# A change to a kernel

A Trainium2 kernel in Tile. Each change is traced through the code before it is run; then its result is given, and at the end why.

## The inputs

From the reference program:

~~~python
D_MODEL = 1024
BATCH = 1
SEQ = 256
DEPTH = 1
N_META = 16
BLOCK_Q = 128
EPS = 1e-6
MLA_HEADS = 8
MLA_Q_RANK = 256
MLA_KV_RANK = 256
MLA_NOPE_DIM = 64
MLA_ROPE_DIM = 32
MLA_V_DIM = 64
MLA_QK_DIM = MLA_NOPE_DIM + MLA_ROPE_DIM
ROPE_THETA = 10000.0
DIFF_HEADS = 4
DIFF_HEAD_DIM = 64
DIFF_V_DIM = 2 * DIFF_HEAD_DIM
DIFF_QK_WIDTH = DIFF_HEADS * 2 * DIFF_HEAD_DIM
DIFF_V_WIDTH = DIFF_HEADS * DIFF_V_DIM
NUM_BUCKETS = 32
MAX_DISTANCE = 128
_S1 = MLA_Q_RANK
_S2 = _S1 + MLA_KV_RANK
_S3 = _S2 + MLA_ROPE_DIM
_S4 = _S3 + DIFF_QK_WIDTH
_S5 = _S4 + DIFF_QK_WIDTH
IN_WIDTH = _S5 + DIFF_V_WIDTH
IN_SPLITS = (_S1, _S2, _S3, _S4, _S5)
MIX_WIDTH = MLA_HEADS * MLA_V_DIM + DIFF_V_WIDTH
PEER_HEADS = 8
PEER_N_KEYS = 128
PEER_N_EXPERTS = PEER_N_KEYS * PEER_N_KEYS
PEER_TOPK = 16
PEER_QUERY_DIM = 256
PEER_SUBKEY_DIM = PEER_QUERY_DIM // 2
PEER_CHUNK = 128
MEM_LEN = 256
HEAD_DIM = 64
CONV_CH = D_MODEL // 4
MOBA_WIDTH = D_MODEL // 2
GLA_WIDTH = D_MODEL // 4
def setup_inputs(seed=0):
    out = dict(first_inputs(seed))
    for name, value in second_inputs(seed + 1).items():
        if name != "x":
            out[name + "_2"] = value
    return out
def setup_inputs(seed=0):
    import zlib
    import numpy as np
    out = dict(_drawn_inputs(seed))
    spreads = {}
    factors = {'mla_q_norm': 5.27,
     'mla_kv_norm': 4.521,
     'mla_qk_norm_q': 5.222,
     'mla_qk_norm_k': 5.171,
     'sc_conv_b_2': 6.914,
     'gla_b_gate_2': 8.0,
     'gla_norm_g_2': 4.787,
     'norm_xattn_g_2': 8.0,
     'norm_mem_g_2': 8.0,
     'ffn_conv_b_2': 27.752,
     'norm_ffn_g_2': 8.0}
    for name, (base, spread) in spreads.items():
        noise = np.random.default_rng([zlib.crc32(name.encode()), seed]).standard_normal(out[name].shape)
        drawn = base * np.exp(spread * noise) if base else spread * noise
        out[name] = __import__('jax').numpy.asarray(drawn.astype(out[name].dtype))
    for name, factor in factors.items():
        out[name] = (out[name] * factor).astype(out[name].dtype)
    return out
~~~

## The kernel

This version passes the check below. Parts that the changes do not touch are left out, as marked.

~~~python
import math
from contextlib import ExitStack
import numpy as np
import concourse.bass as bass
import concourse.tile as tile
from concourse import mybir
F32 = mybir.dt.float32
F32R = mybir.dt.float32r
F16 = mybir.dt.float16
U32 = mybir.dt.uint32
AF = mybir.ActivationFunctionType
OP = mybir.AluOpType
AX = mybir.AxisListType
TABLED = (AF.Exp, AF.Sqrt, AF.Gelu, AF.Silu, AF.Ln)
EPS = 1e-6
P = 128
NM = 16
T = 256
S = NM + T
D = 1024
KD = D // P
NEG = -1e30
FF = 2752
NF = 22
WHOLE = P * (NF - 1)
NSLOT = 90
WARM = 24
ORDER = "K C b C dk C dk k k k dk dk k v b k v q k v q dk dk dq q dq q dq dk dk dq q q dq m dq m m dq m V m m V m V m L V D D D D a a a a"
FEEDS = {"C": ("cq", (0, 1)), "dk": ("dk", (0, 1, 2, 3)), "dq": ("dq", (0, 1, 2, 3)), "k": ("ukn", (0,)), "v": ("uv", (0,)),
# ... lines 30 to 33 left out
BIAS = [30, 0, -60, -200]
MAKERS = {"ckv": "dd", "kr": "a", "cq": "aa", "dk": "aaaa", "dq": "daaa", "ukn": "a", "uv": "a", "uq": "da", "dv": "ddaa",
          "woa": "aaaa", "wob": "aaaa", "xk": "aa", "glr": "a", "gk": "a", "gq": "a", "mk": "aaaa", "mq": "aaaa",
          "mv": "aaaa", "gv": "aa", "go": "da", "cc": "aa", "ch": "aa", "cb": "aa", "wob2": "aaaa", "woa2": "aaaa",
          "xq": "aa", "xv": "aa", "xo": "da", "ua": "a", "ug": "a", "um": "a", "dn": "a"}
AREA = {"s1": 16384, "s2": 6656, "s3": 6656}
def _plan():
    g = []
    def add(name, n, first=0):
        g.extend((name, i) for i in range(first, first + n))
    def steps(order):
        seen = {}
        for t in order.split():
            name, at = FEEDS.get(t, (t, ()))
            if seen.get(t, 0) in at:
                add(name, 1, at.index(seen.get(t, 0)))
            seen[t] = seen.get(t, 0) + 1
# ... lines 51 to 66 left out
def _ffn():
    g = []
    for f in range(NF - 1):
        g += [("ua", f), ("ug", f)]
        if f == 1:
            g.append(("um", NF - 1))
        if f == 5:
            g.append(("dn", NF - 1))
        if f > 1:
            g.append(("dn", f - 2))
    return g + [("dn", NF - 3), ("dn", NF - 2)]
FFN = _ffn()
PLAN = _plan()
def _stat(w):
    k, m = w.shape
    b = w.reshape(k // P, P, m // P, P).transpose(2, 0, 1, 3).reshape(-1, 8, P, P)
    return b.transpose(0, 2, 1, 3)
def _mov(w):
    k, n = w.shape
    j = 1024 // n
    return w.reshape(k // (P * j), j, P, n).transpose(0, 2, 1, 3)
_SWAP = np.concatenate([np.arange(16, 32), np.arange(0, 16)])
def _pad_cols(w, n):
    return np.concatenate([w, np.zeros((w.shape[0], n - w.shape[1]), w.dtype)], 1)
def _units(i):
# ... lines 92 to 105 left out
    dn = i["ffn_w_down_2"][0]
    dn = np.concatenate([dn, np.zeros((NF * P - FF, D), dn.dtype)], 0)
    c = np.ascontiguousarray
    return {
# ... lines 110 to 114 left out
        "wq": _stat(i["peer_w_query"][0]),
        "u": i["peer_u"][0].reshape(P, P, KD, P).transpose(0, 3, 2, 1),
        "v": i["peer_v"][0].reshape(P, P, KD, P),
        "mk": _stat(w2[:, 1280:1792]), "mq": _stat(w2[:, 768:1280]), "mv": _mov(w2[:, 1792:2304]),
        "gq": _stat(w2[:, 2304:2432]), "gk": _stat(w2[:, 2432:2560]), "gv": _mov(w2[:, 2560:2816]),
# ... lines 120 to 122 left out
        "ua": _stat(up[:, :WHOLE]), "ug": _stat(up[:, FF:FF + WHOLE]),
        "um": [None] * (NF - 1) + [_stat(np.concatenate([up[:, WHOLE:FF], up[:, FF + WHOLE:]], 1))[0]],
        "dn": dn.reshape(NF, P, KD, P),
    }
def _cols(v):
    return np.ascontiguousarray(np.reshape(v, (-1, P)).T)
def _vec_list(i):
    def pad(v):
        return np.concatenate([v, np.zeros(P - v.size, v.dtype)])[:, None]
    def halves(v):
        v = np.asarray(v).reshape(-1, 2, FF)
        z = np.zeros((v.shape[0], 2, NF * P - FF), v.dtype)
        z[:, 0] = v[:, 1, WHOLE:]
        return np.concatenate([_cols(np.concatenate([v, z], 2)[a]) for a in range(v.shape[0])], 1)
# ... lines 137 to 160 left out
VEC = {}
_o = 0
for _n, _w in (("attn", 8), ("ffn", 8), ("qn", 2), ("kvn", 2), ("gqn", 1), ("gkn", 1), ("gqr", 1), ("gkr", 1),
               ("dqn", 1), ("dkn", 1), ("subln", 1), ("lamq", 2), ("lamk", 2), ("relb", 4), ("mem", 8), ("mix", 8),
               ("xat", 8), ("ffn2", 8), ("fin", 8), ("scw", 6), ("scb", 2), ("gb", 1), ("gng", 1), ("wg", P),
               ("fcw", 6 * NF), ("fcb", 2 * NF)):
    VEC[_n] = (_o, _w)
    _o += _w
NVEC = _o
def _bucket(d):
    n = np.maximum(d, 0)
    nf = np.maximum(n, 1).astype(np.float32)
    large = 16 + (np.log(nf / np.float32(16)) / np.float32(math.log(8.0)) * np.float32(16)).astype(np.int32)
    return np.where(n < 16, n, np.minimum(large, 31))
NR = 400
def _consts():
# ... lines 177 to 186 left out
    c["iota"] = np.tile(p.astype(f), (P, 1))
# ... lines 188 to 201 left out
    e["far"] = np.tile(np.where(d >= 0, 0.0, NEG).astype(f), (P, 1))
# ... lines 203 to 205 left out
CST, EAR = {}, {}
# ... lines 207 to 211 left out
NEAR = sum(n for _, n in EAR.values())
def _feat(x):
    return np.ascontiguousarray(x.T.reshape(KD, P, -1).transpose(1, 0, 2))
def pack(i):
    u = _units(i)
# ... lines 217 to 221 left out
    return {
# ... lines 223 to 228 left out
        "ear": np.concatenate(list(e.values()) + [np.tile(np.reshape(i["final_norm_g_2"], (1, D)), (P, 1))], 1),
# ... lines 230 to 232 left out
    def __init__(self, t, view, box, shape, chain, dt):
        self.t, self.view, self.box, self.shape, self.chain, self.dt = t, view, box, tuple(shape), chain, dt
    def _of(self, view):
        off = view.__array_interface__["data"][0] - self.t.base
        p0, f0 = divmod(off, self.t.free)
        f1 = f0 + 1 + sum((n - 1) * s for n, s in zip(view.shape[1:], view.strides[1:]))
        return (p0, p0 + view.shape[0], f0, f1)
    def __getitem__(self, idx):
        if self.view is not None:
            v = self.view[idx]
            return _Ref(self.t, v, self._of(v), v.shape, self.chain + (("i", idx),), self.dt)
        s = np.broadcast_to(np.zeros(1, np.int8), self.shape)[idx].shape
        return _Ref(self.t, None, self.box, s, self.chain + (("i", idx),), self.dt)
    def bitcast(self, dt):
        return _Ref(self.t, self.view, self.box, self.shape, self.chain + (("b", dt),), dt)
    def to_broadcast(self, shape):
        return _Ref(self.t, None, self.box, shape, self.chain + (("t", tuple(shape)),), self.dt)
    def rearrange(self, pattern, shape, **kw):
        return _Ref(self.t, None, self.box, shape, self.chain + (("r", pattern, kw),), self.dt)
    def via(self, fn, shape):
        return _Ref(self.t, None, self.box, shape, self.chain + (("f", fn),), self.dt)
# ... lines 254 to 269 left out
    def __init__(self, shape, dt, tag, name):
        keep = np.empty(shape, np.int8)
        self.keep, self.tag, self.name = keep, tag, name
        self.base = keep.__array_interface__["data"][0]
        self.free = int(np.prod(shape[1:]))
        self.tile, self.uses, self.log, self.seq, self.last = None, 0, [], None, None
        self.held = {}
        _Ref.__init__(self, self, keep, (0, shape[0], 0, self.free), shape, (), dt)
# ... lines 278 to 280 left out
TICK, FILL = 10240.0 / 3, 3060.0
AHEAD, PART = 80, 1.0
SINGLE = ("max", "max_index", "match_replace", "reduce_sum", "reduce_max", "tensor_reduce", "reciprocal", "memset")
EARLY = {}
LAG = {"pe": 0.0, "v": 125.0, "s": 143.0, "g": 130.0, "q": 0.0}
CROSS = {"pe": 200.0, "v": 145.0, "s": 150.0, "g": 200.0, "q": 200.0}
class _Engine:
    def __init__(self, flow, name):
        self._flow, self._name = flow, name
    def __getattr__(self, meth):
        return lambda *a, **k: self._flow.op(self._name, meth, a, k)
class Flow:
    def __init__(self, tc, nc):
        self.tc, self.nc = tc, nc
        self.ops, self.tags, self.order = [], {}, {}
        self.bias, self.window, self.psum, self.hold = 0, 60, (), ()
        for n in ("pe", "v", "s", "g", "q"):
            setattr(self, n, _Engine(self, n))
        self.real = {"pe": nc.tensor, "v": nc.vector, "s": nc.scalar, "g": nc.gpsimd, "q": nc.sync}
    def tag(self, tag, pool, bufs):
        self.tags[tag] = (pool, bufs)
        self.order[tag] = []
    def tile(self, shape, dt, tag, name=None):
        t = _Tile(shape, dt, tag, name or tag)
        return t
    def op(self, eng, meth, args, kw):
        o = _Op()
        o.eng, o.meth, o.args, o.kw = eng, meth, args, kw
        o.n = len(self.ops)
        o.prio = o.n + self.bias
        outs = [kw["out"] if "out" in kw else args[0]]
        if kw.get("accum_out") is not None:
# ... lines 313 to 338 left out
    def _track(self, o, a, write, deps):
        p0, p1, f0, f1 = a.box
        keep = []
        for e in a.t.log:
            (b0, b1, g0, g1), w, m = e
            if (write or w) and b0 < p1 and p0 < b1 and g0 < f1 and f0 < g1:
                if m != o.n:
                    deps.add(m)
# ... lines 347 to 351 left out
    def _cost(self, o):
        def free(a):
            return int(np.prod(a.shape[1:]))
# ... lines 355 to 367 left out
        if o.eng == "pe":
# ... lines 369 to 371 left out
            else:
                rhs = args[2]
                m = free(rhs)
                if rhs.dt == F32:
                    o.cost = max(220.0, 4 * m / 2.4 + 5.0)
                    if m < P or rhs.shape[0] < 32:
                        o.cost = 360.0 if rhs.shape[0] < 32 else 250.0
                else:
# ... lines 380 to 382 left out
        elif o.eng == "v":
# ... lines 384 to 393 left out
            tensors = sum(isinstance(a, _Ref) and free(a) > 1 for a in refs) - 1
            o.both = not ps and (tensors > 1 or f < 1) and o.meth not in SINGLE
            if o.meth in ("max", "max_index", "match_replace", "tensor_reduce", "reduce_max", "reduce_sum"):
                src = kw.get("in_", kw.get("in_values", args[1] if len(args) > 1 else None))
# ... lines 398 to 407 left out
    def schedule(self):
# ... lines 409 to 432 left out
        def outrun(o, c):
            for u, (prio, at) in soon[o.eng].items():
                if prio + AHEAD < c[0] and now < at < now + PART * o.cost and fits(ops[u]):
                    return True
            return False
# ... lines 438 to 440 left out
        def fits(o):
            need = {}
            for t in o.tiles:
                for e, end in t.held.items():
                    if e != o.eng and end > now:
                        return False
                if id(t) not in alive:
                    k = need.get(t.tag, 0)
                    if t.seq != nxt[t.tag] + k or busy[t.tag] + k >= self.tags[t.tag][1]:
                        return False
                    need[t.tag] = k + 1
            return True
# ... lines 453 to 455 left out
        while done < len(ops):
            progress = False
            for e in self.real:
                if clock[e] > now or not ready[e]:
                    continue
                aside, pick, best = [], None, None
                tries = 0
                while ready[e] and tries < 400:
                    c = heapq.heappop(ready[e])
                    tries += 1
                    o = ops[c[1]]
                    if not fits(o) or o.cost > 250.0 and e != "q" and outrun(o, c) or o.both and shared["g"] > now:
                        aside.append(c)
                        continue
# ... lines 470 to 563 left out
    def emit(self):
        def real(a):
            return a.real() if isinstance(a, _Ref) else a
        order = self.schedule()
        left = {}
        with self.tc.manual_schedule():
            for o in order:
                for t in o.tiles:
                    if t.tile is None:
                        pool, bufs = self.tags[t.tag]
                        t.tile = pool.tile(list(t.keep.shape), t.dt, name=t.name, tag=t.tag, bufs=bufs)
                f = getattr(self.real[o.eng], o.meth)
                f(*[real(a) for a in o.args], **{k: real(a) for k, a in o.kw.items()})
def build(tc, A, O):
    with ExitStack() as ctx:
        _build(tc, tc.nc, ctx, A, O)
def _build(tc, nc, ctx, A, O):
    fl = Flow(tc, nc)
    PE, V, SC, G, Q = fl.pe, fl.v, fl.s, fl.g, fl.q
    def pool(name, **kw):
        return ctx.enter_context(tc.tile_pool(name=name, bufs=1, **kw))
# ... lines 585 to 590 left out
    fl.psum = ("d", "g", "s", "p")
    fl.tag("dram", dr, 1)
    def one(shape, dt, name):
        fl.tag(name, sb, 1)
        return fl.tile(shape, dt, name)
    vec = one([P, NVEC], F32, "vec")
    cst = one([P, A["cst"].shape[1]], F32, "cst")
    eps = one([P, 2], F32, "eps")
    h1 = one([P, KD, T], F32, "h1")
    ahl = one([P, 2, KD, T], F32R, "ahl")
    ah, al = ahl[:, 0], ahl[:, 1]
    for tag in ("s1", "s2", "s3"):
        fl.tag(tag, sb, 1)
    def area(tag, dt=F32):
        t = fl.tile([P, AREA[tag]], dt, tag)
        at = [0]
        def reg(*dims, back=None):
            n = int(np.prod(dims))
            off = at[0] if back is None else back
            assert off + n <= AREA[tag], (tag, off, dims)
            if back is None:
                at[0] += n
            a = t[:, off:off + n]
            return Grid(a, dims) if len(dims) == 2 else a
        reg.at, reg.tile = at, t
        return reg
    class Grid:
        def __init__(self, flat, dims):
            self.flat, self.dims = flat, dims
# ... lines 620 to 632 left out
    def v_(name, j=0, n=1, rows=slice(None)):
        o = VEC[name][0] + j
        return vec[rows, o:o + n]
    def c_(name, rows=slice(None)):
        o, n = CST[name]
        return cst[rows, o:o + n]
    ident = c_("ident")
    def sm(n=8):
        return fl.tile([P, 32], F32, "sm")[:, :n]
    def bank(tag, name=None):
        return fl.tile([P, 512], F32, tag, name)
    state = {"i": 0}
    def unit(name, hi=None, lo=None):
# ... lines 646 to 648 left out
        by = {"a": "sv", "b": "sg", "c": "vg", "d": "vv"}[by[PLAN[i][1] % len(by)]]
        hi, lo = hi or by[0], lo or by[1]
        state["i"] = i + 1
        early = EARLY.get(name, 0)
        fl.bias -= early
        raw = fl.tile([P, 8, P], F32, "raw")
        Q.dma_start(raw, A["st"][i])
        wh = fl.tile([P, 8, P], F32R, "wh")
        wl = fl.tile([P, 8, P], F32R, "wl")
# ... lines 658 to 661 left out
        (V if lo == "v" else G).tensor_sub(wl, raw, wh.bitcast(F32))
        fl.bias += early
        return wh, wl
    def mm3(out, lh, ll, rh, rl, start, stop, **kw):
        PE.matmul(out, lh, rh, start=start, stop=False, **kw)
        PE.matmul(out, lh, rl, start=False, stop=False, **kw)
        PE.matmul(out, ll, rh, start=False, stop=stop, **kw)
    def stat8(o, w, xh, xl, cols, late=False):
        wh, wl = w
        if late:
            for k in range(8):
                PE.matmul(o, wh[:, k], xh[:, k, cols], start=k == 0, stop=False)
            for k in range(8):
                PE.matmul(o, wh[:, k], xl[:, k, cols], start=False, stop=False)
            for k in range(8):
                PE.matmul(o, wl[:, k], xh[:, k, cols], start=False, stop=k == 7)
            return
        for k in range(8):
            mm3(o, wh[:, k], wl[:, k], xh[:, k, cols], xl[:, k, cols], k == 0, k == 7)
    def wide8(o, w, xhl):
        wh, wl = w
        for k in range(8):
            PE.matmul(o.rearrange("p (a b) -> p a b", (P, 2, T), a=2), wh[:, k], xhl[:, :, k], start=k == 0, stop=False,
                      skip_group_check=True)
            PE.matmul(o[:, T:], wl[:, k], xhl[:, 0, k], start=False, stop=k == 7, skip_group_check=True)
    def dense(name, xh, xl, cols, n, tag="d", w=None, late=False):
        o = bank(tag, name)[:, :n]
        stat8(o, w or unit(name), xh, xl, cols, late)
        return o
    def split(src, hi, lo):
        o = SC.activation(hi, src, AF.Copy)
        V.tensor_sub(lo, src, hi.bitcast(F32))
        return o
    def inv_sqrt(out, acc, scale, e):
        o = SC.activation(out, acc, AF.Sqrt, scale=scale, bias=e)
        V.reciprocal(out, out)
        return o
    def mov(w, n):
        return [a.rearrange("p (k a) c -> p k (a c)", (P, 1024 // n, n), k=1024 // n) for a in w]
    TT = [slice(0, P), slice(P, 2 * P)]
    ALL, XS = slice(0, S), slice(NM, S)
    VC = [slice(0, P), slice(NM, NM + P), slice(NM + P, S)]
    E1, E96 = eps[:, 0:1], eps[:, 1:2]
    KT = [(0, NM), (NM, NM + P), (NM + P, S)]
    QT = [(0, P), (P, 2 * P)]
    def square(src, n, scale=1.0):
        q = fl.tile([P, S], F32, "t")[:, :n]
        SC.activation(q, src, AF.Square, scale=scale)
        return q
    def spread(r, c0, cs, toks, wide=False, tag="g"):
        o = bank(tag)
        for c, (lo, hi) in enumerate(toks):
            n, j = hi - lo, c0 + cs * c
            a = r[:n, j:j + P] if wide else r[:n, j:j + 1].to_broadcast([n, P])
            PE.transpose(o[:, lo:hi], a, c_("ident", slice(0, n))[:, :n])
        return o
    def total(o, sqs, vc):
        for c, sl in enumerate(vc):
            for j, q in enumerate(sqs):
                PE.matmul(o[:, c:c + 1], q[:, sl], c_("one"), start=j == 0, stop=j == len(sqs) - 1)
    def squares(x, n, parts, step, early=None):
        acc = None
        for k in range(0, parts, step):
            q = fl.tile([P, 2 * S], F32, "u")[:, :step * n]
            SC.activation(q.rearrange("p (a b) -> p a b", (P, step, n), a=step), x[:, k:k + step], AF.Square)
            if k + step >= parts and early is not None:
                SC.activation(early, q[:, 0:1], AF.Sqrt)
            if acc is not None:
                V.tensor_add(acc, acc, q)
            else:
                acc = q
        return [acc[:, j * n:(j + 1) * n] for j in range(step)]
    def tok_norm(x, rows=True):
        o = bank("g")
        r = sm(8)
        sq = squares(x, T, KD, 2, r[:, 2:3])
        if rows:
            V.tensor_add(sq[0], sq[0], sq[1])
            sq = sq[:1]
        total(o, sq, TT)
        inv_sqrt(r[:, 0:2], o[:, 0:2], 1.0 / D, E1)
        return r, spread(r, 0, 1, QT)[:, :T] if rows else None
    def gained(x, gain, hi, lo):
        SC.activation(hi, x, AF.Copy, scale=gain)
        V.scalar_tensor_tensor(lo, x, gain, hi.bitcast(F32), op0=OP.mult, op1=OP.subtract)
    r1, r2, r3 = area("s1"), area("s2"), area("s3", F32R)
    x = r1(KD, S)
    V.memset(eps[:, 0:1], EPS)
    V.memset(eps[:, 1:2], 96 * EPS)
    SC.activation(eps[:, 0:1], eps[:, 0:1], AF.Copy)
    SC.dma_start(vec[:, 0:8], A["vec"][:, 0:8])
    for k in range(0, KD, 2):
        (SC if k % 4 else Q).dma_start(x[:, k:k + 2], A["xt"][:, k:k + 2])
        if k == 0:
# ... lines 756 to 759 left out
    def e_(name, rows=slice(None)):
        o, n = EAR[name]
        return ear[rows, o:o + n]
    zero = fl.tile([P, T], F32R, "ch")
    G.memset(zero.bitcast(F32), 0.0)
    warm = bank("p")[:, :T]
    for j in range(WARM):
        PE.matmul(warm, zero[:, :P], zero, start=True, stop=True)
    nh, nl = r3(KD, S), r3(KD, S)
    ckh, ckl, cqh, cql = r3(2, S), r3(2, S), r3(2, T), r3(2, T)
    mq = r1(8, T, back=0)
# ... lines 771 to 778 left out
    rb, wide = r2(NR), r2(1536)
    for k in range(KD):
        gained(x[:, k], v_("attn", k), nh[:, k], nl[:, k])
    pre.append(unit("ckv"))
# ... lines 783 to 792 left out
    o = bank("g")
    total(o, squares(x, S, KD, 2), VC)
    r = sm(12)
    rx, em = r[:, 0:3], r[:, 3:6]
# ... lines 797 to 801 left out
    def inv_rms(acc, m, n, scale, em):
        t = sm(32)[:, :m * n]
        a3, t3 = (a.rearrange("p (c h) -> p c h", (P, m, n), c=m) for a in (acc[:, :m * n], t))
        e3 = em.rearrange("p (c h) -> p c h", (P, m, 1), h=1).to_broadcast([P, m, n])
        V.scalar_tensor_tensor(t3, a3, scale, e3, op0=OP.mult, op1=OP.add)
        SC.activation(t, t, AF.Sqrt)
        V.reciprocal(t, t)
        return t
    def by_head(a, n, m):
        return a.rearrange("p (c f) -> p c f", (P, n, m), c=n)
# ... lines 812 to 820 left out
    def latent(x, n, gain, vc, toks, em, hi, lo):
        acc = bank("g")
        total(acc, squares(x, n, 2, 1), vc)
        r = inv_rms(acc, len(vc), 1, 1.0 / 256, em)
        rep = spread(r, 0, 1, toks)
        for j in range(2):
            V.scalar_tensor_tensor(x[:, j], x[:, j], v_(gain, j), rep[:, :n], op0=OP.mult, op1=OP.mult)
            split(x[:, j], hi[:, j], lo[:, j])
# ... lines 829 to 845 left out
    def latents():
        for j in range(2):
            V.tensor_copy(cq[:, j], dense("cq", nh, nl, XS, T))
            yield
        latent(cq, T, "qn", TT, QT, em[:, 1:3], cqh, cql)
        yield
    def distances():
# ... lines 853 to 855 left out
        drb = fl.tile([4, NR], F32, "dram")
# ... lines 857 to 865 left out
    def pair_norm(name, dst, gain, cols, n, vc, toks, em, tag):
        m = 8 * len(vc)
        acc, w = fl.tile([P, 32], F32, "acc"), wide[:, :64 * m]
# ... lines 869 to 906 left out
    def values():
        wh, wl = mov(unit("uv"), 512)
        first = [fl.tile([P, T], F32R, tag) for tag in ("ch", "cl")]
# ... lines 910 to 930 left out
    def by_head_sums(o, acc, n, m, heads):
        q = fl.tile([P, 2 * S], F32, "u")[:, :512]
        SC.activation(q, o, AF.Square)
        V.reduce_sum(out=acc, in_=heads(q), axis=AX.X)
    def paired(q):
        return q.via(lambda a: bass.AP(tensor=a.tensor, offset=a.offset, ap=[a.ap[0], [256, 2], [160, 2], [1, 96]]), (P, 2, 2, 96))
    def queries():
        acc = fl.tile([P, 32], F32, "acc")
# ... lines 939 to 960 left out
    def diff_queries():
        acc, qt = fl.tile([P, 32], F32, "acc"), Grid(tmp[:, 2944:2944 + 1024], (2, 512))
# ... lines 963 to 986 left out
    def lambdas():
        V.tensor_mul(lam[:, 0:2], v_("lamq", 0, 2), v_("lamk", 0, 2))
        pl = bank("p")
        PE.matmul(pl[:, :2], c_("one").to_broadcast([P, P]), lam[:, 0:2], start=True, stop=True)
        SC.activation(lam[:, 2:4], pl[:, :2], AF.Exp)
        V.tensor_sub(lam[:, 4:5], lam[:, 3:4], lam[:, 2:3])
        V.tensor_scalar(nlam, lam[:, 4:5], -0.2, None, op0=OP.add)
        yield
    NB = [NM + P, S]
    def soft(e, s, bias, scale, m, acc):
        V.tensor_tensor_reduce(out=e, in0=s, in1=bias, op0=OP.add, op1=OP.min, scale=scale, scalar=3e38, accum_out=m)
        SC.activation(e, e, AF.Exp, scale=-1.0, bias=m, accum_out=acc)
    def weigh(b, at, n, a0, a1, v, cols, w):
        pts, pms = w[:, 416:800], w[:, 800:1056]
# ... lines 1001 to 1013 left out
    def mla_head(hd):
        i = hd % 4
        if i == 0:
            mla_head.b, mla_head.st = bank("g"), fl.tile([P, 16], F32, "hs")
# ... lines 1018 to 1052 left out
    def mla_out(j):
        b = bank("g")
        for c in range(2):
            PE.transpose(b[:, TT[c]], om[:, c, P * j:P * j + P], ident)
        split(b[:, :T], ah[:, j], al[:, j])
    ds = sm(32)
    def diff_head(hd):
        w = tmp[:, 1472 * (hd % 3):1472 * (hd % 3) + 1472]
        st = fl.tile([P, 16], F32, "hs")
# ... lines 1062 to 1118 left out
    def mla_heads():
        for hd in range(8):
            mla_head(hd)
            if hd % 4 == 3:
                for j in range(hd // 2 - 1, hd // 2 + 1):
                    mla_out(j)
            yield
    def diff_heads():
        for hd in range(4):
            diff_head(hd)
            yield
    def half_units(name, xh, xl, k0):
        for u in range(4):
            wh, wl = unit(name)
            for i in range(2):
                o = bank("d")[:, :T]
                for k in range(4):
                    mm3(o, wh[:, 4 * i + k], wl[:, 4 * i + k], xh[:, k0 + k], xl[:, k0 + k], k == 0, k == 3)
                V.tensor_add(h1[:, 2 * u + i], h1[:, 2 * u + i], o)
            yield
    def half_dense(*args):
        for _ in half_units(*args):
            pass
# ... lines 1142 to 1146 left out
    for name in ORDER.split():
        if name == "m" and name not in done:
            fl.hold = (fl.ops[-1],)
            Q.dma_start(vec[:, nv:], A["vec"][:, nv:])
            Q.dma_start(cst[:, nc_:], A["cst"][:, nc_:])
            for k in range(0, KD, 4):
                Q.dma_start(h1[:, k:k + 4], A["xt"][:, k:k + 4, XS])
            fl.hold = ()
        done.add(name)
        next(parts[name])
    fl.bias -= 120
    diff_out()
    fl.bias += 120
    half_dense("wob", ah, al, 4)
    def finish(src):
        for k in range(0, KD, 2):
            Q.dma_start(O["o"][:, k:k + 2], src[:, k:k + 2])
        fl.emit()
# ... lines 1165 to 1168 left out
    Q.dma_start(skt[:, :], A["sk"])
    for k in range(KD):
        gained(h1[:, k], v_("ffn", k), ah[:, k], al[:, k])
    rc, rep = tok_norm(h1)
    xn = p2(KD, T, back=0)
    for k in range(KD):
        V.scalar_tensor_tensor(xn[:, k], h1[:, k], v_("ffn", k), rep, op0=OP.mult, op1=OP.mult)
    small = p2(3840, back=2048)
# ... lines 1177 to 1183 left out
    def slots(j, n=1):
        j %= NSLOT
        t, j = (p1, j) if j < 64 else (p3, j - 64)
        return t.tile[:, j * T:(j + n) * T]
    ROUTE = p2.tile[:, 6144:6656].bitcast(F16).rearrange("p (a b) -> p a b", (P, 4, T), a=4)
# ... lines 1189 to 1191 left out
    for g in range(16):
        o = dense("wq", ah, al, slice(0, T), T, late=g == 0)
        qt = fl.tile([P, S], F32, "t")[:, :T]
        SC.activation(qt, o, AF.Copy)
        qts.append(qt)
        if g % 4 == 3:
# ... lines 1198 to 1201 left out
            for c in range(2):
                SC.activation(s_[c].flat[:, (g - 3) * P:(g + 1) * P], ps_s[c], AF.Copy, scale=rc[:, c:c + 1])
    for k in range(KD):
        split(xn[:, k], ah[:, k], al[:, k])
    def top16(src, val, idx):
        V.max(out=val[:, 0:8], in_=src)
        V.max_index(out=idx[:, 0:8], in_max=val[:, 0:8], in_values=src)
        V.match_replace(out=src, in_to_replace=val[:, 0:8], in_values=src, imm_value=-3.3e38)
        V.max(out=val[:, 8:16], in_=src)
        V.max_index(out=idx[:, 8:16], in_max=val[:, 8:16], in_values=src)
    def four(a, n, b, m, k):
        return a.rearrange("p (a b c) -> p a b c", (P, n, b, m), a=n, b=b)
# ... lines 1214 to 1273 left out
    gd = fl.tile([P, 2 * NB16 + 1, 1024], F32, "gd")
    def gates():
        for b in range(NB16):
# ... lines 1277 to 1281 left out
            def row(j):
                r = ROUTE[:, j, 16 * b:16 * b + 16].rearrange("p (b o t) -> p b o t", (P, 8, 1, 2), b=8, o=1)
                return r.to_broadcast([P, 8, P, 2])
# ... lines 1285 to 1291 left out
            flat = [fl.tile([P, 1024], F32, "u") for _ in range(2)]
# ... lines 1293 to 1305 left out
    def gate_load(g, part):
        at = 2048 * (g % 3)
        b = slice(NB16 // 2 * part, NB16 // 2 * part + NB16 // 2)
        t = p2.tile[:, at:at + 2048] if g < LATE else r3.tile[:, at:at + 2048].bitcast(F32)
        side, e = divmod(g, 8)
        Q.dma_start(t.rearrange("p (b e) -> p b e", (P, NB16, P), b=NB16)[:, b],
                    gd[:, side:2 * NB16:2, P * e:P * e + P][:, b])
        loaded[g] = t.rearrange("p (b e t) -> p e b t", (P, 8, NB16, 16), b=NB16, e=8)
    loaded, begun = {}, []
    LATE = (NSLOT + 6) // 8 + 2
    def memory():
        o = bank("g")
        for i in range(4):
            m = fl.tile([P, 2 * S], F32, "u")[:, :2 * T].rearrange("p (k c) -> p k c", (P, 2, T), k=2)
# ... lines 1320 to 1330 left out
        rep = fl.tile([P, S], F32, "t")[:, :T]
# ... lines 1332 to 1334 left out
    def u_unit(j, lo="v"):
        if j % 2 == 0:
            hu[0] = bank("d")
        o = hu[0][:, (j % 2) * T:(j % 2 + 1) * T]
        stat8(o, unit("u", lo=lo), ah, al, slice(0, T))
        if j % 2 == 1:
            SC.activation(slots(j - 1, 2), hu[0], AF.Gelu)
    acc = []
    def v_unit(j, lo="v"):
        if j == 0:
            acc.extend(bank(tag, "acc") for tag in "sspp")
        fl.hold = (begun[-1],) if begun else ()
# ... lines 1347 to 1351 left out
        fl.hold = ()
# ... lines 1353 to 1358 left out
        ch, cl = fl.tile([P, T], F32R, "ch"), fl.tile([P, T], F32R, "cl")
# ... lines 1360 to 1369 left out
        def __init__(self, gen, gates=False):
            self.gen, self.left, self.live, self.gates = gen, 0.0, True, gates
        def step(self, us):
            self.left += us
            while self.live and self.left > 0:
                c = next(self.gen, None)
                if c is None:
                    self.live = False
                else:
                    self.left -= c
        def drain(self):
            self.step(1e9)
# ... lines 1382 to 1396 left out
    for j in range(P - NSLOT, P):
        if j == NSLOT + 6:
            r3 = area("s3", F32R)
            xh, xl, xoh, xol = r3(KD, T), r3(KD, T), r3(2, T), r3(2, T)
        if j == P - 16:
            r2 = area("s2", F32R)
            mh, ml = r2(KD, T), r2(KD, T)
            fl.bias += 200
            rem = memory()
            fl.bias -= 200
        v_unit(j)
    rxm, rxs = rem
# ... lines 1409 to 1423 left out
    FULL = slice(0, T)
# ... lines 1425 to 1440 left out
    for j in range(2):
        V.tensor_mul(xk[:, j], dense("xk", mh, ml, FULL, T), rxs)
    fl.bias += BIAS[0]
    rc, rep = tok_norm(h1)
    fl.bias -= BIAS[0]
    SC.activation(rsb, rep, AF.Copy)
    V.memset(ones64, 1.0)
    pair = [None]
    def gla_gate():
# ... lines 1450 to 1455 left out
        SC.activation(w1_, w1_, AF.Exp, scale=-1.0)
        SC.activation(w1_, w1_, AF.Ln, bias=1.0)
        V.scalar_tensor_tensor(la, la, 0.0, w1_, op0=OP.min, op1=OP.subtract)
        for n in range(4):
            sl = slice(64 * n, 64 * n + 64)
            V.tensor_tensor_scan(out=cs_[:, sl], data0=ones64, data1=la[:, sl], initial=0.0, op0=OP.mult, op1=OP.add)
    def gla_keys():
        V.tensor_mul(gk, dense("gk", ah, al, FULL, T, "s"), rsb)
        yield
        V.scalar_tensor_tensor(gq, dense("gq", ah, al, FULL, T, "p"), 32 ** -0.5, rsb, op0=OP.mult, op1=OP.mult)
        last = cs_.rearrange("p (n c) -> p n c", (P, 4, 64), n=4)[:, :, 63]
        V.tensor_scalar(gsm[:, 0:4], last, 1.0 / 16, None, op0=OP.mult)
        SC.activation(gsm[:, 4:8], gsm[:, 0:4], AF.Exp)
        SC.activation(qd, cs_, AF.Exp, scale=1.0 / 16)
        V.tensor_mul(qd, qd, gq)
        SC.activation(kd, cs_, AF.Exp, scale=-1.0 / 16)
        V.tensor_mul(kd, kd, gk)
        for n in range(4):
            sl = slice(64 * n, 64 * n + 64)
            SC.activation(ke[:, sl], cs_[:, sl], AF.Exp, scale=-1.0 / 16, bias=gsm[:, n:n + 1])
        V.tensor_mul(ke, ke, gk)
        yield
    def by_token(name, n, units, dst, f):
        o = [bank("d")[:, :n] for _ in range(2)]
        j = 1024 // n
        for u in range(units):
            wh, wl = mov(unit(name), n)
            for c in range(2):
                for k in range(j):
                    kk = j * u + k
                    mm3(o[c], ah[:, kk, TT[c]], al[:, kk, TT[c]], wh[:, k], wl[:, k], kk == 0, kk == 7)
            if u == units - 1:
                for c in range(2):
                    SC.activation(dst[:, c], o[c], f, scale=rc[:, c:c + 1])
            yield
    def gla_scores():
        p = bank("g")
        for c in range(2):
            PE.transpose(p[:, TT[c]], ke[:, TT[c]], ident)
        V.tensor_copy(kt[:, :], p[:, :T])
        V.tensor_tensor(four(qz, 2, 4, P, 0), qd.rearrange("p (n o c) -> p n o c", (P, 2, 1, P), n=2, o=1).to_broadcast([P, 2, 4, P]),
                        c_("hm").rearrange("p (n h o) -> p n h o", (P, 1, 4, 1), n=1, o=1).to_broadcast([P, 2, 4, P]), op=OP.mult)
        V.memset(at_, 0.0)
        for c in range(2):
            p = bank("g")
            PE.matmul(p, kd[:, TT[c]], qz[:, 512 * c:512 * c + 512], start=True, stop=True)
            V.copy_predicated(at_[:, 512 * c:512 * c + 512].rearrange("p (h s) -> p h s", (P, 4, P), h=4),
                              c_("tri").bitcast(U32).rearrange("p (o s) -> p o s", (P, 1, P), o=1).to_broadcast([P, 4, P]),
                              p.rearrange("p (h s) -> p h s", (P, 4, P), h=4))
        pu = [bank("g") for _ in range(2)]
        for n in range(3):
            c, half = divmod(n, 2)
            rows = slice(64 * half, 64 * half + 64)
            u = pu[half][:, T * c:T * c + T]
            PE.matmul(u, kt[rows, c], gv[rows, c], start=True, stop=True)
            s3 = sst[:, n].rearrange("p (h e) -> p h e", (P, 4, 64), h=4)
            V.tensor_tensor(s3, u.rearrange("p (h e) -> p h e", (P, 4, 64), h=4),
                            c_("hm").rearrange("p (h o) -> p h o", (P, 4, 1), o=1).to_broadcast([P, 4, 64]), op=OP.mult)
            if n:
                V.scalar_tensor_tensor(sst[:, n], sst[:, n - 1], gsm[:, 4 + n:5 + n], sst[:, n], op0=OP.mult, op1=OP.add)
    def gla_out():
        p = bank("g")
        for c in range(2):
            for h in range(4):
                PE.matmul(p[:, T * c + 64 * h:T * c + 64 * h + 64], at_[:, 512 * c + P * h:512 * c + P * h + P],
                          gv[:, c, 64 * h:64 * h + 64], start=c == 0 and h == 0, stop=False, skip_group_check=True)
            for n in range(max(1, 2 * c), 2 * c + 2):
                rows = slice(64 * (n % 2), 64 * (n % 2) + 64)
                PE.matmul(p[rows, T * c:T * c + T], qd[:, 64 * n:64 * n + 64], sst[:, n - 1],
                          start=False, stop=n == 3, skip_group_check=True)
        sq = fl.tile([P, 2 * S], F32, "u")[:, :512]
        SC.activation(sq, p, AF.Square)
        z = sm(16)
        V.reduce_sum(out=z[:, 0:8], in_=by_head(sq, 8, 64), axis=AX.X)
        inv_sqrt(z[:, 8:16], z[:, 0:8], 1.0 / 64, E1)
        zb = z[:, 8:16].rearrange("p (c f) -> p c f", (P, 8, 1), f=1).to_broadcast([P, 8, 64])
        V.tensor_tensor(by_head(og.flat, 8, 64), by_head(p, 8, 64), zb, op=OP.mult)
        V.tensor_mul(og.flat, og.flat, go.flat)
        b = bank("g")
        for j in range(2):
            for c in range(2):
                PE.transpose(b[:, T * j + P * c:T * j + P * c + P], og[:, c, P * j:P * j + P], ident)
        for j in range(2):
            gained(b[:, T * j:T * j + T], v_("gng"), xh[:, j], xl[:, j])
    def conv():
        for j in range(2):
            V.tensor_mul(cc[:, j], dense("cc", ah, al, FULL, T), rsb)
            yield
        for j in range(2):
            V.tensor_mul(cu[:, j], dense("ch", ah, al, FULL, T), rsb)
            V.tensor_mul(cu[:, j], cu[:, j], cc[:, j])
            V.tensor_scalar(ca[:, j], cu[:, j], v_("scw", 4 + j), v_("scb", j), op0=OP.mult, op1=OP.add)
            V.scalar_tensor_tensor(ca[:, j, 1:], cu[:, j, :T - 1], v_("scw", 2 + j), ca[:, j, 1:], op0=OP.mult, op1=OP.add)
            V.scalar_tensor_tensor(ca[:, j, 2:], cu[:, j, :T - 2], v_("scw", j), ca[:, j, 2:], op0=OP.mult, op1=OP.add)
            yield
        for j in range(2):
            V.tensor_mul(cu[:, j], dense("cb", ah, al, FULL, T), rsb)
            V.tensor_mul(cu[:, j], cu[:, j], ca[:, j])
            split(cu[:, j], xh[:, 2 + j], xl[:, 2 + j])
            yield
    def moba_head(hd):
        j, rows = hd // 2, slice(64 * (hd % 2), 64 * (hd % 2) + 64)
        w = tmp[:, 768 * (hd % 4):768 * (hd % 4) + 768]
        pts = w[:, 384:768]
        s, pt, st = bank("s"), bank("p"), fl.tile([P, 16], F32, "hs")
        for q in range(2):
            n = P * (q + 1)
            sq, e = s[:, P * q:P * q + n], w[:, P * q:P * q + n]
            PE.matmul(sq, mq[rows, j, TT[q]], mk[rows, j, :n], start=True, stop=True)
            soft(e, sq, c_("dist")[:, T - n:], -2.0 ** -(hd + 1), st[:, q:q + 1], st[:, 2 + q:3 + q])
            V.reciprocal(st[:, 4 + q:5 + q], st[:, 2 + q:3 + q])
            V.tensor_scalar(e, e, st[:, 4 + q:5 + q], None, op0=OP.mult)
            for m in range(q + 1):
                at = P * (q + m)
                PE.transpose(pt[:, at:at + P], e[:, m * P:(m + 1) * P], ident)
        SC.activation(pts, pt[:, :384], AF.Copy)
        if hd % 2 == 0:
            pair[0] = bank("g")[:, :T]
        v = slice(64 * hd, 64 * hd + 64)
        PE.matmul(pair[0][rows], mv2[:, 0, v], pts[:, :T], start=True, stop=False, skip_group_check=True)
        PE.matmul(pair[0][rows, P:], mv2[:, 1, v], pts[:, T:], start=False, stop=True, skip_group_check=True)
    def moba_keys():
        for j in range(4):
            V.tensor_mul(mk[:, j], dense("mk", ah, al, FULL, T), rsb)
            yield
    def moba_queries():
        for j in range(4):
            V.scalar_tensor_tensor(mq[:, j], dense("mq", ah, al, FULL, T), c_("mqs")[:, j:j + 1], rsb, op0=OP.mult, op1=OP.mult)
            yield
    def moba_heads():
        for hd in range(8):
            moba_head(hd)
            if hd % 2:
                split(pair[0], xh[:, 4 + hd // 2], xl[:, 4 + hd // 2])
            yield
    def once(f):
        f()
        yield
    convs, keys2 = conv(), gla_keys()
    parts = {"lr": once(gla_gate), "gk": keys2, "gq": keys2, "mk": moba_keys(), "mq": moba_queries(),
             "mv": by_token("mv", 512, 4, mv2, AF.Copy), "h": moba_heads(), "gv": by_token("gv", 256, 2, gv, AF.Copy),
             "S": once(gla_scores), "go": by_token("go", 256, 2, go, AF.Silu), "O": once(gla_out),
             "cc": convs, "ch": convs, "cb": convs, "wob2": half_units("wob2", xh, xl, 4), "woa2": half_units("woa2", xh, xl, 0)}
    for name in ORDER2.split():
        next(parts[name])
    xq = mq
    for k in range(KD):
        gained(h1[:, k], v_("xat", k), ah[:, k], al[:, k])
    fl.bias += BIAS[1]
    rc, _ = tok_norm(h1, False)
    fl.bias -= BIAS[1]
    nrc = sm(2)
    V.tensor_scalar(nrc, rc[:, 0:2], -1.0, None, op0=OP.mult)
    for j in range(2):
        SC.activation(xq[:, j], dense("xq", ah, al, FULL, T, late=j == 0), AF.Copy, scale=-0.125)
    def xattn_head(hd):
        j, rows = hd // 2, slice(64 * (hd % 2), 64 * (hd % 2) + 64)
        s, pt, st = bank("s"), bank("p"), fl.tile([P, 16], F32, "hs")
        w = tmp[:, 1024 * hd:1024 * hd + 1024]
        for c in range(2):
            sc = s[:, T * c:T * c + T]
            PE.matmul(sc, xq[rows, j, TT[c]], xk[rows, j], start=True, stop=True)
            V.tensor_reduce(out=st[:, 6 + c:7 + c], in_=sc, axis=AX.X, op=OP.min)
            V.tensor_mul(st[:, c:c + 1], st[:, 6 + c:7 + c], rc[:, c:c + 1])
            e = w[:, T * c:T * c + T]
            SC.activation(e, sc, AF.Exp, scale=nrc[:, c:c + 1], bias=st[:, c:c + 1], accum_out=st[:, 2 + c:3 + c])
            V.reciprocal(st[:, 4 + c:5 + c], st[:, 2 + c:3 + c])
            V.tensor_scalar(e, e, st[:, 4 + c:5 + c], None, op0=OP.mult)
            for m in range(2):
                PE.transpose(pt[:, m * T + c * P:m * T + c * P + P], e[:, m * P:(m + 1) * P], ident)
        pts = w[:, 512:1024]
        SC.activation(pts, pt, AF.Copy)
        if hd % 2 == 0:
            pair[0] = bank("g")[:, :T]
        for m in range(2):
            PE.matmul(pair[0][rows], xv[:, m, 64 * hd:64 * hd + 64], pts[:, m * T:m * T + T], start=m == 0, stop=m == 1)
    o = [bank("d")[:, :T] for _ in range(2)]
    for u in range(2):
        wh, wl = mov(unit("xv"), T)
        for c in range(2):
            for k in range(4):
                kk = 4 * u + k
                mm3(o[c], mh[:, kk, TT[c]], ml[:, kk, TT[c]], wh[:, k], wl[:, k], kk == 0, kk == 7)
    for c in range(2):
        V.tensor_scalar(xv[:, c], o[c], rxm[:, c:c + 1], None, op0=OP.mult)
    fl.bias += BIAS[3]
    for hd in range(4):
        xattn_head(hd)
        if hd % 2:
            split(pair[0], xoh[:, hd // 2], xol[:, hd // 2])
    fl.bias -= BIAS[3]
    for u in range(2):
        wh, wl = unit("xo")
        for i in range(4):
            o = bank("d")[:, :T]
            for k in range(2):
                mm3(o, wh[:, 2 * i + k], wl[:, 2 * i + k], xoh[:, k], xol[:, k], k == 0, k == 1)
            V.tensor_add(h1[:, 4 * u + i], h1[:, 4 * u + i], o)
    for k in range(KD):
        gained(h1[:, k], v_("ffn2", k), ah[:, k], al[:, k])
    fl.bias += BIAS[2]
    rc, rep = tok_norm(h1)
    SC.activation(rsb, rep, AF.Copy)
    fl.bias -= BIAS[2]
    facc = [bank(tag, "facc") for tag in "sspp"]
    NORMED = 4
    r3b = area("s3", F32R)
    flat = r3b(2 * KD * T)
    nhl = flat.rearrange("p (a k t) -> p a k t", (P, 2, KD, T), a=2, k=KD)
    mh_, ml_ = r3b(T), r3b(T)
    fl.bias += 250
    for k in range(KD):
        t = fl.tile([P, 2 * S], F32, "u")[:, :T]
        V.scalar_tensor_tensor(t, h1[:, k], v_("ffn2", k), rsb, op0=OP.mult, op1=OP.mult)
        split(t, flat[:, T * k:T * k + T], flat[:, T * (KD + k):T * (KD + k) + T])
    fl.bias -= 250
    FOUR = [(c, half) for c in range(2) for half in range(2)]
    r2 = area("s2")
    hT, fin, junk = [r2(512) for _ in range(4)], r2(D), r2(512)
    def up(name, dst, j, tag):
        o = fl.tile([P, S], F32, "t")[:, :T]
        if j % NF < NORMED:
            V.tensor_mul(o, dense(name, ah, al, FULL, T, tag, late=j in (0, NF)), rsb)
        else:
            b = bank(tag, name)
            wide8(b, unit(name), nhl)
            SC.activation(o, b[:, T:], AF.Copy)
            V.tensor_tensor(o, b[:, :T], o, op=OP.add)
        SC.activation(dst, o, AF.Copy, scale=v_("fcw", 4 * NF + j))
        V.scalar_tensor_tensor(dst[:, 1:], o[:, :T - 1], v_("fcw", 2 * NF + j), dst[:, 1:], op0=OP.mult, op1=OP.add)
        V.scalar_tensor_tensor(dst[:, 2:], o[:, :T - 2], v_("fcw", j), dst[:, 2:], op0=OP.mult, op1=OP.add)
    def gate(f, sg, fa, fg, rows, ch, cl):
        SC.activation(sg, fa, AF.Silu, bias=v_("fcb", f, 1, rows))
        V.scalar_tensor_tensor(sg, fg, v_("fcb", NF + f, 1, rows), sg, op0=OP.add, op1=OP.mult)
        return split(sg, ch, cl)
    held, down = {}, {}
    def down_part(f, parts):
        ch, cl, n = held[f]
        wh, wl = down[f]
        for c, half in parts:
            rh, rl = (a[:n, 4 * half:4 * half + 4].rearrange("p k c -> p (k c)", (n, 512)) for a in (wh, wl))
            o = facc[2 * c + half]
            for k, (a, b) in enumerate(((ch, rh), (ch, rl), (cl, rh))):
                PE.matmul(o, a[:n, TT[c]], b, start=f == 0 and k == 0, stop=f == NF - 2 and k == 2)
    for name, f in FFN:
        w = tmp[:, 768 * (f % 4):768 * (f % 4) + 768]
        fa, fg, sg = w[:, :T], w[:, T:2 * T], w[:, 2 * T:3 * T]
        if name == "ua":
            up("ua", fa, f, "d")
        elif name == "ug":
            up("ug", fg, NF + f, "g" if f else "d")
            ch, cl = fl.tile([P, T], F32R, "ch"), fl.tile([P, T], F32R, "cl")
            held[f] = ch, cl, P
            last = gate(f, sg, fa, fg, slice(0, P), ch, cl)
        elif name == "um":
            n = FF - WHOLE
            up("um", cu[:, 0], f, "d")
            Q.dma_start(cu[:n, 1], cu[n:2 * n, 0])
            held[f] = mh_, ml_, n
            gate(f, ca[:n, 0], cu[:n, 0], cu[:n, 1], slice(0, n), mh_[:n], ml_[:n])
        else:
            down[f] = unit("dn")
            if f < NF - 3 or f == NF - 1:
                down_part(f, FOUR)
            if f in (6, 8, 10, 12):
                c, half = divmod(f // 2 - 3, 2)
                o = bank("d")
                for k in range(4):
                    PE.transpose(o[:, P * k:P * k + P], h1[:, 4 * half + k, TT[c]], ident)
                SC.activation(hT[2 * c + half], o, AF.Copy)
            if f == 4:
                Q.dma_start(fin, A["ear"][:, NEAR:])
    for part in FOUR:
        for f in (NF - 3, NF - 2):
            down_part(f, (part,))
    r = sm(16)
    fl.hold = (last,)
    SC.activation(r[:, 12:13], c_("one"), AF.Sqrt)
    fl.hold = ()
    for c in range(2):
        for i in (2 * c, 2 * c + 1):
            V.tensor_tensor(hT[i], facc[i], hT[i], op=OP.add)
            SC.activation(junk, hT[i], AF.Square, accum_out=r[:, i:i + 1])
        for i in range(2 * c, 2 * c + 2 - c):
            (V if c else G).tensor_mul(hT[i], hT[i], fin[:, 512 * (i % 2):512 * (i % 2) + 512])
        V.tensor_add(r[:, 4 + c:5 + c], r[:, 2 * c:2 * c + 1], r[:, 2 * c + 1:2 * c + 2])
        inv_sqrt(r[:, 6 + c:7 + c], r[:, 4 + c:5 + c], 1.0 / D, E1)
    SC.activation(hT[2], hT[2], AF.Copy, scale=r[:, 7:8])
    V.scalar_tensor_tensor(hT[3], hT[3], r[:, 7:8], fin[:, 512:], op0=OP.mult, op1=OP.mult)
    for i in range(2):
        V.tensor_scalar(hT[i], hT[i], r[:, 6:7], None, op0=OP.mult)
    for i in range(4):
        (SC if i == 2 else Q).dma_start(O["o"][:, i // 2, 512 * (i % 2):512 * (i % 2) + 512], hT[i])
    fl.emit()
_SHAPES = (("st", (len(PLAN), P, 8, P)), ("xt", (P, KD, S)), ("mt", (P, KD, T)), ("sk", (P, 16, P)), ("vec", (P, NVEC)),
           ("cst", (P, sum(n for _, n in CST.values()))), ("ear", (P, NEAR + D)))
def kernel(**inputs):
    import concourse.bacc as bacc
    from concourse.bass_utils import run_bass_kernel_spmd
    arrays = {n: np.ascontiguousarray(a) for n, a in pack({k: np.asarray(v) for k, v in inputs.items()}).items()}
    nc = bacc.Bacc("TRN2", target_bir_lowering=False, num_devices=1)
    ins = {n: nc.dram_tensor(n, s, F32, kind="ExternalInput").ap() for n, s in _SHAPES}
    outs = {"o": nc.dram_tensor("o", (P, 2, D), F32, kind="ExternalOutput").ap()}
    with tile.TileContext(nc) as tc:
        build(tc, ins, outs)
    r = run_bass_kernel_spmd(nc, [arrays], core_ids=[0])
    o = r.results[0]["o"]
    return np.ascontiguousarray(o.transpose(1, 0, 2).reshape(1, T, D))
~~~

## The check

Each version is built for the chip and then run in the instruction-level simulator with its race detector on. The run must end, and the outputs must be finite and agree with the reference within bounds. A version can fail by a data race, a semaphore race, a deadlock, NaN or inf, wrong values, a read of memory that it has not written, or a refusal by the build. The simulator fills memory that was never written with NaN and refuses most reads of bytes that still belong to an earlier tile. Tile gives a tile its slot at its first write; tiles of one tag take their slots in the order in which the code first writes them, while other ready work may be reordered; a deadlock over slots is found when the kernel is built. The race detector takes semaphore waits and drains, with what follows from them, as order. Queue order serves between TensorE's matmuls and transposes, except in the row-tile case below; on another engine it does not order a compute instruction's write after an earlier compute instruction's read, whatever the distance. It also counts as data races, when nothing orders them, two engines on one PSUM bank and 32-partition quadrant, reads included; two matmuls from different row tiles of one tiling mode into one bank and quadrant; and two Pool instructions in which different Q7 cores both read or both write the same 16 partitions, the cores being counted from each operand's start partition. A wait on an engine's compute instruction covers its earlier compute instructions. Most reads of SBUF or PSUM bytes last written under another tensor's name are refused, padding included.

## Change 1, to the kernel above

~~~diff
--- before.py
+++ after.py
@@ -1658,17 +1658,15 @@
     SC.activation(rsb, rep, AF.Copy)
     fl.bias -= BIAS[2]
     facc = [bank(tag, "facc") for tag in "sspp"]
-    NORMED = 4
+    NORMED = 12
     r3b = area("s3", F32R)
     flat = r3b(2 * KD * T)
     nhl = flat.rearrange("p (a k t) -> p a k t", (P, 2, KD, T), a=2, k=KD)
     mh_, ml_ = r3b(T), r3b(T)
-    fl.bias += 250
-    for k in range(KD):
+    def normed(k):
         t = fl.tile([P, 2 * S], F32, "u")[:, :T]
         V.scalar_tensor_tensor(t, h1[:, k], v_("ffn2", k), rsb, op0=OP.mult, op1=OP.mult)
         split(t, flat[:, T * k:T * k + T], flat[:, T * (KD + k):T * (KD + k) + T])
-    fl.bias -= 250
     FOUR = [(c, half) for c in range(2) for half in range(2)]
     r2 = area("s2")
     hT, fin, junk = [r2(512) for _ in range(4)], r2(D), r2(512)
@@ -1707,6 +1705,8 @@
             ch, cl = fl.tile([P, T], F32R, "ch"), fl.tile([P, T], F32R, "cl")
             held[f] = ch, cl, P
             last = gate(f, sg, fa, fg, slice(0, P), ch, cl)
+            if 2 < f < 3 + KD:
+                normed(f - 3)
         elif name == "um":
             n = FF - WHOLE
             up("um", cu[:, 0], f, "d")
~~~

### Trace

1. The hunks, in order.
   - Hunk 1a: `NORMED = 4` becomes 12. This moves the branch in `up` between `dense(... ah, al ...)` times `rsb` and `wide8(b, unit(name), nhl)`.
   - Hunk 1b: the loop over `k in range(KD)` that filled `flat` (tile of tag "s3", F32R, 2*8*256 = 4096 columns) becomes a function `normed(k)`. The bias of 250 around it goes. The function touches "u" tiles, `h1`, `rsb` and `flat`.
   - Hunk 2: in the "ug" branch, `normed(f - 3)` is called for `2 < f < 3 + KD`, so f = 3..10 and k = 0..7.

2. Coverage of `flat`. `normed(k)` writes columns 256k..256k+255 (high part) and 256(8+k)..256(8+k)+255 (low part). k = 0 gives 0..255 and 2048..2303; k = 4 gives 1024..1279 and 3072..3327; k = 7 gives 1792..2047 and 3840..4095. All 4096 columns are filled, but only once ug of f = 10 has been coded. `nhl` is `flat.rearrange("p (a k t) -> p a k t")`, the same bytes. `mh_` and `ml_` follow at 4096..4351 and 4352..4607, inside 6656.

3. Do the ordinary blocks read `nhl` only after step 2? For "ua" the index is j = f, and for "ug" it is j = 22 + f, so `j % NF` is f in both. f = 0, 3 and 11 are below 12 and use `ah`, `al` and `rsb`. The first wide block is f = 12, after `normed(7)` at f = 10, and the last is f = 20. For these the write precedes the read in code, and the reads depend on writes to the same tile. This part closes on `if j % NF < NORMED` together with `2 < f < 3 + KD`.

4. The arithmetic of the dense branch for f = 4..11. `ah` and `al` hold h1 times the ffn2 gain, from the `gained(h1[:, k], v_("ffn2", k), ...)` loop. The product is multiplied by `rsb`, which equals normalising the input first. No printed line after that loop rewrites `ah`, `al`, `h1` or `rsb`; the transposes at dn 6, 8, 10 and 12 only read h1. `tag` is "d" for ua and "g" for ug in either branch, so the rotation of bank tags is unchanged. The late flag is true only for j in (0, 22), as before.

5. The operands of `normed`. `scalar_tensor_tensor` runs on V with SBUF operands `h1[:, k]` and `rsb` and a [P, 1] scalar, writing a new "u" tile. `split` is a ScalarE copy into F32R and a V subtraction. They are the same instructions as before, merely placed later. The "u" tile dies after the subtraction, and no later "u" tile is taken in the printed FFN code except by the next `normed`, so no circular wait over slots appears here.

6. The remaining caller of `up` is "um". `_ffn()` for f = 0 gives ua0, ug0. For f = 1 it gives ua1, ug1, then `g.append(("um", NF - 1))`, that is ("um", 21). f = 2 gives ua2, ug2, dn0. f = 3 comes next, with ug3 as the first call of `normed`. So um is the fifth entry, before every call of `normed`.
   - Which branch does it take? `up("um", cu[:, 0], f, "d")` passes j = 21, and 21 % 22 = 21 is not below 12. It therefore runs `wide8(b, unit(name), nhl)`.
   - `wide8` issues `PE.matmul(..., wh[:, k], xhl[:, :, k], ...)` for k = 0..7 and a second matmul with `xhl[:, 0, k]`. These read all 4096 columns of `flat`.

7. Does anything write those bytes under the r3b tile before um? In code order after `r3b = area("s3", F32R)`: the definitions of `flat`, `nhl`, `mh_` and `ml_` write nothing; ua0, ug0, ua1 and ug1 are dense and do not touch the tile. The first writes into it are `gate(... mh_[:n], ml_[:n])` of um itself, after the matmuls and in other columns. Before the change, the removed loop supplied all eight k slices.

8. Can scheduling rescue it? `_track` records dependencies on ops already in the tile's log when an op is coded. The um matmuls are coded when no writer of `flat` exists, so later `normed` writes are ordered after these reads (write after read), never before. The left-out part of `_track` cannot supply a writer that has not been coded. The physical slot last held the earlier "s3" tile with `xh`, `xl`, `xoh`, `xol`, another tile's data. The read is the first access of the new tile, and a tile receives its slot only at its first write.

9. Weighing. Steps 3 to 5 close, and no space is added. Step 6 stands on every schedule: the um matmuls read `nhl` with no write under that tile. Wrong values would be the consequence if the bytes were accepted, but the refusal of an unwritten or foreign read is met first. The forecast is a failure by a read of memory not written under its own tile, at the first `wide8` matmul of "um".

Verdict before the run: it reads memory that it has not written, or goes out of bounds (chance of passing: 2 in 100).

### Result

The version read memory that it had not written, or went out of bounds.

~~~text
RuntimeError: Attempt to read data for sbuf tensor s3_12429 (id: 1474) accessed memory that's potentially conflicting with
  - s3_9687 (line 574, 
~~~

## Trying a fix

Steps 6 to 8 found this fault: likely `s3_12429` (id 1474) is the `r3b` tile and `s3_9687`, printed with line 574 before the message is cut, the earlier "s3" tile. Block 21 needs an input already written; `ah`, `al` supply it without moving `PLAN` entries.

~~~diff
--- before.py
+++ after.py
@@ -1673,5 +1673,5 @@
     def up(name, dst, j, tag):
         o = fl.tile([P, S], F32, "t")[:, :T]
-        if j % NF < NORMED:
+        if j % NF < NORMED or j == NF - 1:
             V.tensor_mul(o, dense(name, ah, al, FULL, T, tag, late=j in (0, NF)), rsb)
         else:
~~~

Block 21 now multiplies `ah` and `al` and scales by `rsb`, the same product, with one "d" bank and one "um" unit as before. Every remaining `wide8` call has f from 12 to 20, after `normed(7)` at f = 10. The remaining risk is a changed schedule: "u" tiles and the late "s3" writes may meet a slot or ordering fault hidden so far. The tracked dependencies make that unlikely. Chance of passing: 90 in 100.

The patched version passed the check.

The run confirms that the rest of change 1 passes once um leaves `nhl`; the patched version was not run on a chip. The patch cures the fault: um reads `ah` and `al`, already written, with no order added. It gives up the `wide8` form for that block. Another place is `_ffn()`, with um after ug10 and its "dn" entry later still; no run tested that.

## Why change 1 failed

The deciding rule is the checker's: most reads of a tile's bytes, these matmuls' included, are accepted only after a write under that tile's own name, and are refused where the bytes were last written under another tile's name. In the passing kernel the loop over `KD`, coded before the FFN loop, filled `flat` ahead of every reader, um included. On a chip um would multiply its weights by stale or other operands, so its values would be wrong by the code (not run).

The trace in hindsight. The forecast was right, and by the real cause. Step 6 decided it, by placing um fifth and computing 21 % 22 = 21; steps 7 and 8 showed that no writer precedes it and that scheduling cannot supply one. Step 4 is false in one phrase: "No printed line after that loop rewrites `ah`, `al`, `h1` or `rsb`". After the `gained` loop for "ffn2", `SC.activation(rsb, rep, AF.Copy)` writes `rsb` from `tok_norm(h1)`, before the FFN loop; that write is what makes the product right. Step 8 rests partly on `_track`, part of which is left out, though a writer not yet coded cannot be in its log. The patched version keeps the delayed `normed` and the threshold of 12, and its pass supports steps 3 to 5.

To carry over. When a fill is spread over later trips of a loop and a threshold selects its readers, list every caller in the real order, including the odd one whose index (21 here) passes the threshold while its place in the order is early.
